# A change to a kernel

A Trainium2 kernel in raw Bass for eight cores. Each change is traced through the code before it is run; then its result is given, and at the end why.

## The inputs

From the reference program:

~~~python
D_MODEL = 1024
BATCH = 16
SEQ = 4096
DEPTH = 1
POOL_GROUPS = 4
POOL_WINDOWS = (2, 4, 8, 16)
POOL_WIDTH = D_MODEL // 2
POOL_GROUP_DIM = POOL_WIDTH // POOL_GROUPS
N_HEADS = 8
QK_NOPE_DIM = 128
QK_ROPE_DIM = 64
V_DIM = 128
Q_LORA = D_MODEL // 4
KV_LORA = D_MODEL // 8
QK_DIM = QK_NOPE_DIM + QK_ROPE_DIM
ROPE_THETA = 10000.0
Q_BLOCK = 128
D_FF = 4 * D_MODEL
EPS = 1e-6
IN_COLS = POOL_WIDTH + Q_LORA + KV_LORA + QK_ROPE_DIM + 2 * D_MODEL
SPLITS = tuple(np.cumsum([POOL_WIDTH, Q_LORA, KV_LORA, QK_ROPE_DIM, D_MODEL]).tolist())
def setup_inputs(seed: int = 0) -> dict:
    key = jax.random.key(seed)
    ks = jax.random.split(key, 24)
    L, D = DEPTH, D_MODEL
    def w(k, shape, fan_in):
        return jax.random.normal(k, shape, jnp.float32) * fan_in ** -0.5
    def gain(k, shape):
        return 1.0 + 0.01 * jax.random.normal(k, shape, jnp.float32)
    x = jax.random.normal(ks[0], (BATCH, SEQ, D), jnp.float32)
    offsets = jax.random.randint(ks[1], (BATCH, 1), 0, 1024, jnp.int32)
    positions = (jnp.arange(SEQ, dtype=jnp.int32)[None, :] + offsets).astype(jnp.int32)
    return {
        "x": x,
        "positions": positions,
        "g_mix": gain(ks[2], (L, D)),
        "w_in": w(ks[3], (L, D, IN_COLS), D),
        "b_gate": 0.01 * jax.random.normal(ks[4], (L, 2 * D), jnp.float32),
        "pool_w": w(ks[5], (L, POOL_GROUPS, POOL_GROUP_DIM, POOL_GROUP_DIM), POOL_GROUP_DIM),
        "pool_scale": gain(ks[6], (L, POOL_WIDTH)),
        "w_pool_proj": w(ks[7], (L, POOL_WIDTH, D), POOL_WIDTH),
        "g_q": gain(ks[8], (L, Q_LORA)),
        "w_uq": w(ks[9], (L, Q_LORA, N_HEADS * QK_DIM), Q_LORA),
        "g_kv": gain(ks[10], (L, KV_LORA)),
        "w_ukv": w(ks[11], (L, KV_LORA, N_HEADS * (QK_NOPE_DIM + V_DIM)), KV_LORA),
        "w_attn_proj": w(ks[12], (L, N_HEADS * V_DIM, D), N_HEADS * V_DIM),
        "w_out": w(ks[13], (L, D, D), D),
        "g_mlp": gain(ks[14], (L, D)),
        "w_mlp_in": w(ks[15], (L, D, D_FF), D),
        "w_mlp_out": w(ks[16], (L, D_FF, D), D_FF),
        "g_final": gain(ks[17], (D,)),
    }
~~~

## The kernel

This version passes the check below. Parts that the changes do not touch are left out, as marked.

~~~python
import math
import numpy as np
import concourse.bass as bass
import concourse.mybir as mybir
from concourse.bass_utils import run_bass_kernel_spmd
F32 = mybir.dt.float32
BF16 = mybir.dt.bfloat16
I32 = mybir.dt.int32
U8 = mybir.dt.uint8
ALU = mybir.AluOpType
AF = mybir.ActivationFunctionType
D = 1024
T = 512
NH = 8
NP = NH // 2
EPS = 1e-6
SCALE = 1.0 / math.sqrt(192.0)
NSLOT = 5
N_CORES = 8
C_GMIX, C_GMLP, C_GFIN, C_PSC, C_GQ, C_GKV, C_BG, C_INVF, C_SGN, C_EPS, NCOL = 0, 8, 16, 24, 28, 30, 31, 47, 48, 49, 50
HOST_PIECES = ([("z", i) for i in range(4)] + [("g", i) for i in range(8)] + [("wqr", 0)]
               + [("wo", i) for i in range(4)] + [("w1", i) for i in range(16)] + [("w2", i) for i in range(16)])
MADE_PIECES = [("wqa", 0)] + [("wpp", i) for i in range(2)] + [("wvo", i) for i in range(4)]
WSC = {p: i for i, p in enumerate(HOST_PIECES + MADE_PIECES)}
ZSETS = [[4, 5], [6, 7], [0, 1], [2, 3]]
ZORDER = [4, 5, 6, 7, 0, 1, 2, 3]
def lhs_piece(W, colsets):
    K = W.shape[0]
    kc = K // 128
    out = np.zeros((128, 2048), np.float32)
    blocks = [W[:, cs].reshape(kc, 128, 128).transpose(1, 0, 2) for cs in colsets]
    arr = np.stack(blocks, axis=1).reshape(128, -1)
    out[:, : arr.shape[1]] = arr
    return out
def host_prep(inp):
# ... lines 36 to 51 left out
    for kind, i in HOST_PIECES:
# ... lines 53 to 70 left out
    wpp = np.ascontiguousarray(f(inp["w_pool_proj"])[0].reshape(4, 128, 1024).transpose(1, 0, 2)).reshape(128, 4096)
# ... lines 72 to 88 left out
    invcnt = np.tile((1.0 / np.arange(1, 17, dtype=np.float32))[None, :], (128, 1)).astype(np.float32)
    return dict(wst=wst, A1=A1, A2=A2, A3=A3, A4=A4, poolwt=poolwt, wpp=wpp, cols=cols, ident=ident, tri=tri,
                invcnt=invcnt)
def build(nseq=2, nch=8):
    S_LEN = nch * T
    NTOK = nseq * S_LEN
    NCHUNK = nseq * nch
    nc = bass.Bass("TRN2", target_bir_lowering=False)
    x_d = nc.dram_tensor("x", [NCHUNK, 128, 8 * T], F32, kind="ExternalInput").ap()
    pos_d = nc.dram_tensor("pos", [1, NTOK], I32, kind="ExternalInput").ap()
    wst_d = nc.dram_tensor("wst", [len(HOST_PIECES), 128, 2048], F32, kind="ExternalInput").ap()
    A1_d = nc.dram_tensor("A1", [128, 2048], F32, kind="ExternalInput").ap()
    A2_d = nc.dram_tensor("A2", [128, 1024], F32, kind="ExternalInput").ap()
    A3_d = nc.dram_tensor("A3", [128, 1024], F32, kind="ExternalInput").ap()
    A4_d = nc.dram_tensor("A4", [128, 8192], F32, kind="ExternalInput").ap()
    poolwt_d = nc.dram_tensor("poolwt", [128, 512], F32, kind="ExternalInput").ap()
    wpp_d = nc.dram_tensor("wpp", [128, 4096], F32, kind="ExternalInput").ap()
    cols_d = nc.dram_tensor("cols", [128, NCOL], F32, kind="ExternalInput").ap()
    ident_d = nc.dram_tensor("ident", [128, 128], F32, kind="ExternalInput").ap()
    tri_d = nc.dram_tensor("tri", [128, 128], F32, kind="ExternalInput").ap()
    invcnt_d = nc.dram_tensor("invcnt", [128, 16], F32, kind="ExternalInput").ap()
    out_d = nc.dram_tensor("out", [NCHUNK, 128, 8 * T], F32, kind="ExternalOutput").ap()
    wsc_d = nc.dram_tensor("wsc", [len(WSC), 128, 2048], BF16).ap()
    ctxs = []
    def sb(name, shape, dt):
        cm = nc.sbuf_tensor(name, shape, dt)
        ctxs.append(cm)
        return cm.__enter__()
    def ps(name, shape, dt):
        cm = nc.psum_tensor(name, shape, dt)
        ctxs.append(cm)
        return cm.__enter__()
    def sem(name):
        cm = nc.semaphore("s_" + name)
        ctxs.append(cm)
        return cm.__enter__()
    ring = sb("ring", [128, NSLOT * 2048], BF16)
    X = [sb("X%d" % i, [128, 8, T], F32) for i in range(2)]
    hT1 = sb("hT1", [128, 8, T], BF16)
    hT2 = sb("hT2", [128, 8, T], BF16)
    fTu = sb("fT", [128, 32768], U8)
# ... lines 130 to 136 left out
    PTu = sb("PT", [128, 8192], U8)
    esu = sb("esum", [128, 8192], U8)
    oru = sb("osb_rs", [128, 8192], U8)
    oT = sb("oT", [128, 8, T], BF16)
    rbufu = sb("rbuf", [128, 6144], U8)
# ... lines 142 to 145 left out
    onesf = sb("onesf", [128, 128], F32)
# ... lines 147 to 156 left out
    banks = [psS[:, i, :] for i in range(4)] + [psO[:, i, :] for i in range(2)] + [psJ[:, i, :] for i in range(2)]
    def V(t, off, nbytes, dt):
        return t[:, off:off + nbytes].bitcast(dt)
# ... lines 160 to 166 left out
    wppf = V(fTu, 16384, 16384, F32).rearrange("p (g n) -> p g n", g=4)
# ... lines 168 to 170 left out
    PT = [V(PTu, 2048 * i, 2048, BF16).rearrange("p (e t) -> p e t", e=2) for i in range(4)]
    NPT = 4
# ... lines 173 to 175 left out
    esum = [V(esu, 4096 * i, 4096, F32).rearrange("p (e t) -> p e t", e=2) for i in range(2)]
# ... lines 177 to 190 left out
    A3s = hT2[:, 6:8, :].rearrange("p a (b c) -> p (a b) c", c=128)
    A4b = X[1][:].rearrange("p a t -> p (a t)").bitcast(BF16)
    A4s = A4b.rearrange("p (h n) -> p h n", h=8)
    made = [V(rbufu, 0, 4096, BF16), hT2[:, 0:4, :].rearrange("p a t -> p (a t)")]
    zdst = [uT[:, g, 16:528] for g in range(4)] + [cq[:, 0, :], cq[:, 1, :], ckv, kr]
    def col(i):
        return cols[:, i:i + 1]
    class Eng:
        def __init__(self, e):
            self.e, self.met, self.held = e, {}, None
        def wait_ge(self, sem, val):
            if val <= self.met.get(sem.name, 0):
                return
            self.met[sem.name] = val
            if self.held:
                self.e.wait_ge(*self.held)
            self.held = (sem, val)
        def flush(self):
            if self.held:
                self.e.wait_ge(*self.held)
            self.held = None
            return self.e
        def go(self, ins):
            held, self.held = self.held, None
            if held:
                ins._wait_ge(*held)
            return ins
    pe, dve, act, pool, sp = Eng(nc.tensor), Eng(nc.vector), Eng(nc.scalar), Eng(nc.gpsimd), Eng(nc.sync)
    xsem, osem, psem = sem("x"), sem("out"), sem("pos")
    x0sem = [sem("x0_%d" % q) for q in range(4)]
    rsem = [sem("ring%d" % s) for s in range(NSLOT)]
    MADE = [("wpp", 0), ("wvo", 0), ("wvo", 1), ("wpp", 1), ("wvo", 2), ("wvo", 3)]
    msem = {p: sem("w_%s%d" % p) for p in MADE_PIECES}
    rcast, wback = [sem("cast%d" % i) for i in range(NSLOT)], [sem("back%d" % i) for i in range(NSLOT)]
    s_cols, s_inv, s_ident, s_tri, s_poolw, s_wppf = [sem(n) for n in
# ... lines 226 to 228 left out
    s_wqam, s_wqae, s_wpsc = sem("wqa_mm"), sem("wqa_ev"), sem("wpp_scaled")
    s_mm, s_mD, s_mA = sem("made_mm"), sem("made_evD"), sem("made_evA")
# ... lines 231 to 235 left out
    kts, krd = sem("kt"), sem("kr")
    qamm, qaA, qaD = sem("qabs_mm"), sem("qabs_evA"), sem("qabs_evD")
    qrmm, qre, rts, qrs = sem("qr_mm"), sem("qr_ev"), sem("rt"), sem("qr")
    krsw, qrsw = sem("kr_swap"), sem("qr_swap")
    halos, pst, dadd, dxt, dhc = [sem(n) for n in ("halo_in", "pooled", "pool_add", "pool_edge", "halo_out")]
    msk, smm, exps, pvmm, esad, finmm, fln, frc, ocA, ocD, ots = [sem(n) for n in
        ("mask", "s_mm", "exp", "pv_mm", "esum", "fin_mm", "fin_ln", "fin_rec", "o_evA", "o_evD", "oT")]
    gpl, gvo, gtt, yts = sem("gp_mm"), sem("gv_mm"), sem("gate_mul"), sem("yT")
    womm, woad = sem("wo_mm"), sem("x_add")
    n1sq, n1ad, n1mm, n1ln, n1rs, n1h = [sem("n1_" + n) for n in ("sq", "add", "mm", "ln", "rstd", "h")]
# ... lines 246 to 249 left out
    NKB = [4 * (ci % nch) + 4 for ci in range(NCHUNK)]
    NU = [NP * n for n in NKB]
    U0 = [sum(NU[:ci]) for ci in range(NCHUNK + 1)]
    TAIL = (8, 24)
    NPM = 2
    def masked(ci, u):
        p, kb = divmod(u, NKB[ci])
        b = kb - (NKB[ci] - 4)
        return 4 * NP * (ci - NPM) + 4 * p + b + 1 if b >= 0 and ci >= NPM else 0
    def mlp_upto(ci, u):
        return 8 + (504 - sum(TAIL)) * (u + 1) // NU[ci] if 1 <= ci < NCHUNK else 0
    def mlp1_done(m):
        return min(m, 256) // 8
    def mlp2_done(m):
        return max(m - 256, 0) // 32
    def sums_after(ci):
        out = {}
        for p in range(1, NP):
            out.setdefault(p * NKB[ci] + (0 if NKB[ci] == 4 else 2), []).append(("f", p - 1))
        if ci + 1 < NCHUNK:
            u = NU[ci] // 4 + (2 if NKB[ci] == 4 else 4)
            assert u not in out
            out[u] = [("n", 0)]
        return out
    def slot_items(ci):
        out = [("s", 0), ("s", 1)]
        for u in range(0, NU[ci], 2):
            if u + 2 < NU[ci]:
                out += [("s", u + 2), ("s", u + 3)]
            out += AFTER[ci].get(u, [])
        return out + [("f", NP - 1)]
    AFTER = [sums_after(ci) for ci in range(NCHUNK)]
    ITEMS = [slot_items(ci) for ci in range(NCHUNK)]
    SLOT = [{it: k % 2 for k, it in enumerate(ITEMS[ci])} for ci in range(NCHUNK)]
# ... lines 284 to 286 left out
    P1BANK = {j: k % 8 for k, j in enumerate(P1JOBS)}
    WOBANK = [0, 1, 2, 3, 4, 6, 7, 5]
    NFBANK = 5
    PIECES = []
    for ci in range(NCHUNK + 1):
        if ci < NCHUNK:
            PIECES += [(ci, "z", i) for i in range(4)] + [(ci, "g", i) for i in range(4)] + [(ci, "wqr", 0), (ci, "g", 4)]
            PIECES += [(ci, "wqa", 0)] + [(ci, "g", i) for i in range(5, 8)]
        if ci >= 1:
            PIECES += [(ci, "w1", i) for i in range(16)] + [(ci, "w2", i) for i in range(16)]
        if ci < NCHUNK:
            PIECES += [(ci, "wpp", 0), (ci, "wvo", 0), (ci, "wvo", 1), (ci, "wpp", 1), (ci, "wvo", 2), (ci, "wvo", 3)]
            PIECES += [(ci, "wo", i) for i in range(4)]
    PAT = {p: g for g, p in enumerate(PIECES)}
    FIRST = {}
# ... lines 302 to 304 left out
    CAST = set(FIRST.values())
    BACKS = [sum(1 for q in range(g % NSLOT, g + 1, NSLOT) if q in CAST) for g in range(len(PIECES))]
    def landed(g):
        s = g % NSLOT
        return (rcast[s], 16 * BACKS[g]) if g in CAST else (rsem[s], 16 * (g // NSLOT + 1 - BACKS[g]))
    def z_out(n, ci):
        return (zD, 4 * ci + n // 2 + 1) if n % 2 == 0 else (zA, 4 * ci + n // 2 + 1)
    def qabs_out(h, ci):
        return (qaA, 4 * ci + h // 2 + 1) if h % 2 == 0 else (qaD, 4 * ci + h // 2 + 1)
    def ft_out(fc, ci):
        return fsq, 32 * ci + fc + 1
    def piece_free(g):
        ci, kind, i = PIECES[g]
# ... lines 318 to 334 left out
    def load_x_norm(ci):
        if ci >= 3:
            sp.wait_ge(osem, 16 * (ci - 2))
        if ci == 1:
            sp.wait_ge(n1h, 8)
        if ci == 2:
            sp.wait_ge(s_mm, 24)
        sp.flush().dma_start(out=X[max(ci - 1, 0) % 2][:].rearrange("p a t -> p (a t)"), in_=x_d[ci]).then_inc(xsem, 16)
    def load_x_residual(ci):
        if ci + 1 < NCHUNK:
            sp.wait_ge(n1h, 8 * (ci + 2))
        else:
            sp.wait_ge(osem, 16 * (ci - 1))
        sp.flush().dma_start(out=X[ci % 2][:].rearrange("p a t -> p (a t)"), in_=x_d[ci]).then_inc(xsem, 16)
    def x_norm_in(ci):
        return xsem, 16 * (2 * ci - 1)
    def x_residual_in(ci):
        return xsem, 16 * (2 * ci + 2 if ci + 1 < NCHUNK else 2 * NCHUNK - 1)
    def load_pos(ci):
        if ci >= 1:
            sp.wait_ge(yts, 8 * ci)
        sp.flush().dma_start(out=posi, in_=pos_d[0:1, ci * T:(ci + 1) * T].partition_broadcast(128)).then_inc(psem, 16)
    def store_last():
        ci = NCHUNK - 1
        for q in range(4):
            sp.wait_ge(nfo, 8 * ci + 2 * q + 2)
            sp.flush().dma_start(out=out_d[ci][:, 1024 * q:1024 * (q + 1)],
                                 in_=X[ci % 2][:, 2 * q:2 * q + 2, :].rearrange("p a t -> p (a t)")).then_inc(osem, 16)
    def store(ci):
        sp.wait_ge(nfo, 8 * ci + 8)
        sp.flush().dma_start(out=out_d[ci], in_=X[ci % 2][:].rearrange("p a t -> p (a t)")).then_inc(osem, 16)
    def slot_free(eng, g):
        if g >= NSLOT:
            eng.wait_ge(*piece_free(g - NSLOT))
            if g - NSLOT in CAST:
                eng.wait_ge(wback[g % NSLOT], 16 * BACKS[g - NSLOT])
    def load_piece(g):
        s = g % NSLOT
        p = PIECES[g][1:]
        slot_free(sp, g)
        if p in msem:
            sp.wait_ge(msem[p], 16)
        else:
            sp.wait_ge(wback[FIRST[p] % NSLOT], 16 * BACKS[FIRST[p]])
        sp.flush().dma_start(out=ring[:, s * 2048:(s + 1) * 2048], in_=wsc_d[WSC[p]]).then_inc(rsem[s], 16)
    def cast_piece(g):
        s = g % NSLOT
        slot_free(pool, g)
        pool.flush().dma_start(out=ring[:, s * 2048:(s + 1) * 2048], in_=wst_d[HOST_PIECES.index(PIECES[g][1:])]
                               ).then_inc(rcast[s], 16)
    def write_back(g):
        s = g % NSLOT
        sp.wait_ge(*landed(g))
        sp.flush().dma_start(out=wsc_d[WSC[PIECES[g][1:]]], in_=ring[:, s * 2048:(s + 1) * 2048]).then_inc(wback[s], 16)
    def swap_key(ci):
        sp.wait_ge(*z_out(3, ci))
        if ci:
            sp.wait_ge(kts, 2 * ci)
        sp.flush().dma_start(out=krs[0:96, :], in_=kr[32:128, :]).then_inc(krsw, 16)
        sp.flush().dma_start(out=krs[96:128, :], in_=kr[0:32, :]).then_inc(krsw, 16)
    def swap_queries(ci):
        sp.wait_ge(qre, 4 * ci + 4)
        sp.wait_ge(cqns, 2 * ci + 2)
        sp.wait_ge(ckvns, ci + 1)
        for b in range(4):
            o, i = 32 * b, 32 * (b + 1 - 2 * (b % 2))
            sp.flush().dma_start(out=qsw[o:o + 32], in_=qf[i:i + 32]).then_inc(qrsw, 16)
    def write_made(n):
        sp.wait_ge(s_mD, 2 * n + 2)
        sp.wait_ge(s_mA, 2 * n + 2)
        sp.flush().dma_start(out=wsc_d[WSC[MADE[n]]], in_=made[n % 2]).then_inc(msem[MADE[n]], 16)
    def sp_program():
        for q in range(4):
            nc.sync.dma_start(out=X[0][:, 2 * q:2 * q + 2, :].rearrange("p a t -> p (a t)"),
                              in_=x_d[0][:, 1024 * q:1024 * (q + 1)]).then_inc(x0sem[q], 16)
        nc.sync.dma_start(out=cols[:], in_=cols_d[:, :]).then_inc(s_cols, 16)
        nc.sync.dma_start(out=invcnt[:], in_=invcnt_d[:, :]).then_inc(s_inv, 16)
        load_pos(0)
        for g, (ci, kind, i) in enumerate(PIECES):
            if ci == 0 and kind == "wqr":
                sp.wait_ge(s_wqae, 4)
                sp.flush().dma_start(out=wsc_d[WSC[("wqa", 0)]], in_=V(rbufu, 0, 4096, BF16)).then_inc(msem[("wqa", 0)], 16)
            if ci == 0 and (kind, i) in MADE:
                n = MADE.index((kind, i))
                if n == 0:
                    load_x_norm(1)
                    sp.wait_ge(pst, 4)
                    sp.wait_ge(krd, 1)
                    sp.wait_ge(qamm, 8)
                    sp.flush().dma_start(out=wppf, in_=wpp_d.rearrange("p (g n) -> p g n", g=4)).then_inc(s_wppf, 16)
                write_made(n)
            if g in CAST:
                write_back(g)
            else:
                load_piece(g)
            if (ci, kind, i) == (0, "wvo", 1):
                load_x_residual(0)
            if (kind, i) == ("z", 3) and 1 <= ci < NCHUNK - 1:
                load_x_norm(ci + 1)
            if 1 <= ci < NCHUNK and (kind, i) == ("w2", 8):
                load_x_residual(ci)
            if (kind, i) == ("z", 0) and ci >= 1:
                load_pos(ci)
            if (kind, i) == ("z", 2) and ci >= 2:
                store(ci - 2)
            if kind == "wqr":
                swap_key(ci)
            if (kind, i) == ("g", 7):
                swap_queries(ci)
        store(NCHUNK - 2)
        store_last()
        nc.sync.wait_ge(osem, 16 * (NCHUNK + 3))
    freed_by = {}
    def take(b, gives):
        if b in freed_by:
            pe.wait_ge(*freed_by[b])
        freed_by[b] = gives
    def piece(ci, kind, i):
        g = PAT[(ci, kind, i)]
        s = g % NSLOT
        pe.wait_ge(*landed(g))
        return ring[:, s * 2048:(s + 1) * 2048]
    def chain(b, lhs, rhs, done, ready=None):
        n = len(lhs)
        for k in range(n):
            if ready:
                pe.wait_ge(*ready(k))
            ins = pe.go(nc.tensor.matmul(out=banks[b], lhsT=lhs[k], rhs=rhs[k], start=(k == 0), stop=(k == n - 1)))
        ins.then_inc(done, 1)
    def pe_z(ci, n):
        zp, j = divmod(n, 2)
        b = P1BANK[("z", n)]
        take(b, z_out(n, ci))
        rv = piece(ci, "z", zp).rearrange("p (j k m) -> p j k m", j=2, k=8)
        chain(b, [rv[:, j, kc, :] for kc in range(8)], [hT1[:, kc, :] for kc in range(8)], zmm,
              lambda k: (n1h, 8 * ci + k + 1))
    def pe_gate(ci, n):
        b = P1BANK[("g", n)]
        take(b, (gev, 16 * ci + n + 1))
        gv = piece(ci, "g", n // 2).rearrange("p (j k m) -> p j k m", j=2, k=8)
        chain(b, [gv[:, n % 2, kc, :] for kc in range(8)], [hT1[:, kc, :] for kc in range(8)], gmm)
    def pe_n1_sum(ci, b):
        pe.wait_ge(s_const, 1)
        chain(b, [onesb[:]] * 4, [sqS[:, k, :] for k in range(4)], n1mm, lambda k: (n1ad, 4 * ci + k + 1))
    def pe_n2_sum(ci):
        b = P1BANK[("n2", 0)]
        take(b, (n2ln, ci + 1))
        chain(b, [onesb[:]] * 8, [sqB[:, kc, :] for kc in range(8)], n2mm, lambda k: (n2sq, 4 * ci + k // 2 + 1))
    def pe_nf_sum(ci, b):
        take(b, (nfln, ci + 1))
        chain(b, [onesb[:]] * 4, [sqS[:, k, :] for k in range(4)], nfmm, lambda k: (nfad, 4 * ci + k + 1))
    def pe_latent_sums(ci):
        for i, sl in enumerate(((0, 1), (2,))):
            b = P1BANK[("ss", i)]
            take(b, (lnq, 2 * ci + i + 1))
            pe.wait_ge(sqs, 2 * ci + i + 1)
            chain(b, [onesb[:] for _ in sl], [sq[:, k, :] for k in sl], ssqmm)
    def pe_ktrans(ci):
        c = ci % nch
        b = P1BANK[("kt", 0)]
        take(b, (ckvt, ci + 1))
        pe.wait_ge(ckvns, ci + 1)
        for i in range(4):
            ins = pe.go(nc.tensor.transpose(out=banks[b].bitcast(BF16)[:, i * 128:(i + 1) * 128],
                        in_=ckvnT[:, c * T + i * 128:c * T + (i + 1) * 128], identity=identb[:]))
        ins.then_inc(ktr, 1)
    def pe_qabs(ci):
        wv = piece(ci, "wqa", 0).rearrange("p (k h c) -> p k h c", k=2, h=8)
        pe.wait_ge(cqns, 2 * ci + 2)
        for h in range(NH):
            b = P1BANK[("qa", h)]
            take(b, qabs_out(h, ci))
            chain(b, [wv[:, rc, h, :] for rc in range(2)], [cqnT[:, rc, :] for rc in range(2)], qamm)
    def pe_qr(ci):
        wv = piece(ci, "wqr", 0)[:, 0:1024].rearrange("p (j k m) -> p j k m", j=4, k=2)
        pe.wait_ge(cqns, 2 * ci + 2)
        for j in range(4):
            b = P1BANK[("qr", j)]
            take(b, (qre, 4 * ci + j + 1))
            chain(b, [wv[:, j, rc, :] for rc in range(2)], [cqnT[:, rc, :] for rc in range(2)], qrmm)
    def pe_mlp(ci, m):
        if m < 256:
# ... lines 517 to 524 left out
            if kc == 7:
                ins.then_inc(m1mm, 1)
        else:
            d, kc = divmod(m - 256, 32)
# ... lines 529 to 538 left out
    def pe_attention(ci):
        c = ci % nch
        nkb = NKB[ci]
        u0 = U0[ci]
        def scores(u):
# ... lines 544 to 551 left out
            if u == 0:
                pe.wait_ge(krd, ci + 1)
                pe.wait_ge(ckvt, ci + 1)
                pe.wait_ge(s_const, 3)
# ... lines 556 to 564 left out
        def rotary(u):
            p, kb = divmod(u, nkb)
            off = max(0, kb - 4 * c) * 128
            b = 2 * SLOT[ci][("s", u)]
            for e in range(2):
                ins = pe.go(nc.tensor.matmul(out=banks[b + e][:, off:512],
                            lhsT=kr2[64 * e:64 * e + 64, kb * 128:(kb + 1) * 128],
                            rhs=qr[64 * e:64 * e + 64, p, off:512], start=False, stop=True))
            ins.then_inc(smm, 1)
        def row_sums(p):
            b = 2 * SLOT[ci][("f", p)]
            for e in range(2):
                take(b + e, (fln, NP * ci + p + 1))
            pe.wait_ge(s_const, 2)
            pe.wait_ge(esad, u0 + (p + 1) * nkb)
            for e in range(2):
                ins = pe.go(nc.tensor.matmul(out=banks[b + e], lhsT=onesf[:], rhs=esum[p % 2][:, e, :], start=True,
                            stop=True))
            ins.then_inc(finmm, 1)
        def between(u):
            for kind, i in AFTER[ci].get(u, ()):
                if kind == "f":
                    row_sums(i)
                else:
                    b = 2 * SLOT[ci][("n", 0)]
                    take(b, (n1ln, ci + 2))
                    take(b + 1, (n1ln, ci + 2))
                    pe_n1_sum(ci + 1, b)
        scores(0)
        scores(1)
        for u in range(NU[ci]):
# ... lines 596 to 605 left out
            if kb == 0:
                take(4, (ocA, NP * ci + p + 1))
                take(5, (ocD, NP * ci + p + 1))
            pe.wait_ge(exps, u0 + u + 1)
            if masked(ci, u):
                pe.wait_ge(msk, masked(ci, u))
            for e in range(2):
                ins = pe.go(nc.tensor.matmul(out=banks[4 + e][:, off:512], lhsT=ckvtok[:, kb, :],
                            rhs=PT[(u0 + u) % NPT][:, e, off:512], start=(kb == 0), stop=(kb == nkb - 1)))
            ins.then_inc(pvmm, 1)
            if u % 2 == 0:
                between(u)
# ... lines 618 to 626 left out
    def pe_gate_phase(ci):
        for mc in range(8):
            b0, b1 = 2 * (mc % 4), 2 * (mc % 4) + 1
            wpv = piece(ci, "wpp", mc // 4).rearrange("p (j g m) -> p j g m", j=4, g=4)
            take(b0, (gtt, 16 * ci + 2 * mc + 1))
            chain(b0, [wpv[:, mc % 4, g, :] for g in range(4)], [pooledT[:, g, :] for g in range(4)], gpl)
            wvv = piece(ci, "wvo", mc // 2).rearrange("p (j h m) -> p j h m", j=2, h=8)
            take(b1, (gtt, 16 * ci + 2 * mc + 2))
            pe.wait_ge(ots, NP * ci + NP)
            chain(b1, [wvv[:, mc % 2, h, :] for h in range(8)], [oT[:, h, :] for h in range(8)], gvo)
        if ci >= 1:
            pe_nf_sum(ci - 1, NFBANK)
    def pe_wout(ci):
        for d in range(8):
            wv = piece(ci, "wo", d // 2).rearrange("p (j k m) -> p j k m", j=2, k=8)
            take(WOBANK[d], (woad, 8 * ci + d + 1))
            for k in range(8):
                pe.wait_ge(yts, 8 * ci + k + 1)
                ins = pe.go(nc.tensor.matmul(out=banks[WOBANK[d]], lhsT=wv[:, d % 2, k, :], rhs=yT[:, k, :], start=(k == 0),
                            stop=(k == 7)))
            ins.then_inc(womm, 1)
    def pe_wqa():
        pe.wait_ge(s_A1, 16)
        pe.wait_ge(s_A2, 16)
        for n in range(4):
            rc, hg = divmod(n, 2)
            b = P1BANK[("g", n)]
            take(b, (s_wqae, n + 1))
            for i in range(4):
                ins = pe.go(nc.tensor.matmul(out=banks[b][:, i * 128:(i + 1) * 128],
                            lhsT=A1s[:, hg * 4 + i, rc * 128:(rc + 1) * 128], rhs=A2s[:, hg * 4 + i, :],
                            start=True, stop=True))
            ins.then_inc(s_wqam, 1)
    def made_out(n):
        return (s_mD, n // 2 + 1) if n % 2 == 0 else (s_mA, n // 2 + 1)
    def pe_made(n):
        (kind, q), r = MADE[n // 4], n % 4
# ... lines 664 to 670 left out
        else:
            pe.wait_ge(s_A3, 16)
            for e in range(2):
                h = 2 * r + e
                pe.wait_ge(s_A4[h // 2], 16)
                ins = pe.go(nc.tensor.matmul(out=banks[b][:, e * 256:(e + 1) * 256], lhsT=A3s[:, h, :],
                            rhs=A4s[:, h, q * 256:(q + 1) * 256], start=True, stop=True))
        ins.then_inc(s_mm, 1)
    def made_evict(n):
        (kind, q), r = MADE[n // 4], n % 4
        out = made[(n // 4) % 2]
        if kind == "wpp":
            return (out.rearrange("p (j g m) -> p j g m", j=4, g=4)[:, :, r, :],
                    banks[6 + n % 2].rearrange("p (j m) -> p j m", j=4))
        return (out.rearrange("p (j h m) -> p j h m", j=2, h=8)[:, :, 2 * r:2 * r + 2, :],
                banks[6 + n % 2].rearrange("p (e j m) -> p j e m", e=2, j=2))
    def made_after(ci, u):
        return range(2 * (u - 4), 2 * (u - 4) + 2) if ci == 0 and u >= 4 else ()
    def pe_program():
        take(0, (n1ln, 1))
        pe_n1_sum(0, 0)
        pe.wait_ge(s_ident, 16)
        for ci in range(NCHUNK):
            for n in range(5):
                pe_z(ci, n)
            if ci >= 1:
                pe_n2_sum(ci - 1)
            for n in range(5, 8):
                pe_z(ci, n)
            pe_latent_sums(ci)
            if ci == 0:
                pe_wqa()
            for n in range(8):
                pe_gate(ci, n)
            pe_qr(ci)
            for n in range(8, 10):
                pe_gate(ci, n)
            pe_ktrans(ci)
            pe_qabs(ci)
            for n in range(10, 16):
                pe_gate(ci, n)
            pe_attention(ci)
            pe_gate_phase(ci)
            pe_wout(ci)
        pe_n2_sum(NCHUNK - 1)
        for m in range(512):
            pe_mlp(NCHUNK - 1, m)
        pe_nf_sum(NCHUNK - 1, 0)
    def act_z(ci, n):
        zi = ZORDER[n]
        if zi < 4:
            act.wait_ge(halos, ci + 1)
        act.wait_ge(zmm, 8 * ci + n + 1)
        act.go(nc.scalar.activation(out=zdst[zi], in_=banks[P1BANK[("z", n)]], func=AF.Copy)).then_inc(zA, 1)
    def act_gate(ci, n):
        mc, i = divmod(n, 2)
        if ci == 0:
            act.wait_ge(s_bgh, 1)
        else:
            act.wait_ge(gtt, 16 * ci)
        act.wait_ge(gmm, 16 * ci + n + 1)
        act.go(nc.scalar.activation(out=gts[:, 8 * i + mc, :], in_=banks[P1BANK[("g", n)]], func=AF.Tanh,
               scale=0.5, bias=bgh[:, 8 * i + mc:8 * i + mc + 1])).then_inc(gev, 1)
    def act_rstd(src, mm, k, ln, rs_):
        act.wait_ge(mm, k + 1)
        act.go(nc.scalar.activation(out=rstdn[:], in_=src, func=AF.Ln, scale=1.0 / D, bias=col(C_EPS))).then_inc(ln, 1)
        act.wait_ge(ln, k + 1)
        act.go(nc.scalar.activation(out=rstdn[:], in_=rstdn[:], func=AF.Exp, scale=-0.5)).then_inc(rs_, 1)
    def act_n2_squares(ci):
        for k in range(4):
            act.wait_ge(woad, 8 * ci + 2 * k + 2)
            act.go(nc.scalar.activation(out=sqB[:, 2 * k:2 * k + 2, :], in_=X[ci % 2][:, 2 * k:2 * k + 2, :],
                   func=AF.Square)).then_inc(n2sq, 1)
    def act_nf_squares(ci):
        for k in range(4):
            act.wait_ge(m2ad, 8 * ci + 2 * k + 2)
            if 4 * ci + k:
                act.wait_ge(nfad, 4 * ci + k)
            act.wait_ge(n1ad, 4 * min(ci + 3, NCHUNK))
            act.go(nc.scalar.activation(out=sqF, in_=X[ci % 2][:, 2 * k:2 * k + 2, :],
                   func=AF.Square)).then_inc(nfsq, 1)
    def act_relu(ci, fc):
        if fc >= 3:
            act.wait_ge(*ft_out(fc - 3, ci))
        act.wait_ge(m1mm, 32 * ci + fc + 1)
        act.go(nc.scalar.activation(out=rbuf[fc % 3], in_=banks[6 + fc % 2], func=AF.Relu)).then_inc(rel, 1)
    def act_n1_square(ci, k):
        act.wait_ge(*(x_norm_in(ci) if ci else (x0sem[k], 16)))
        if ci >= 3:
            act.wait_ge(nfad, 4 * (ci - 2))
        if 4 * ci + k:
            act.wait_ge(n1ad, 4 * ci + k)
        act.go(nc.scalar.activation(out=sqF, in_=X[max(ci - 1, 0) % 2][:, 2 * k:2 * k + 2, :],
               func=AF.Square)).then_inc(n1sq, 1)
    def act_attention(ci):
        c = ci % nch
        nkb = NKB[ci]
        u0 = U0[ci]
        def exponential(u):
            off = max(0, u % nkb - 4 * c) * 128
            b = 2 * SLOT[ci][("s", u)]
            if u0 + u >= NPT:
                act.wait_ge(pvmm, u0 + u + 1 - NPT)
                act.wait_ge(esad, u0 + u + 1 - NPT)
            act.wait_ge(smm, u0 + u + 1)
            act.go(nc.scalar.activation(out=PT[(u0 + u) % NPT][:, :, off:512], in_=psS[:, b:b + 2, off:512],
                   func=AF.Exp, scale=SCALE)).then_inc(exps, 1)
        def reciprocal(p):
            n = NP * ci + p
            b = 2 * SLOT[ci][("f", p)]
            if n >= 1:
                act.wait_ge(ots, n)
            act.wait_ge(finmm, n + 1)
            act.go(nc.scalar.activation(out=rs, in_=psS[:, b:b + 2, :], func=AF.Ln)).then_inc(fln, 1)
            act.wait_ge(fln, n + 1)
            act.go(nc.scalar.activation(out=rs, in_=rs, func=AF.Exp, scale=-1.0)).then_inc(frc, 1)
        exponential(0)
        exponential(1)
        for u in range(NU[ci]):
# ... lines 790 to 805 left out
            if kb == nkb - 1:
                n = NP * ci + p
                if n >= 1:
                    act.wait_ge(ots, n)
                act.wait_ge(pvmm, u0 + u + 1)
                act.go(nc.scalar.activation(out=osb[:, 0, :], in_=banks[4], func=AF.Copy)).then_inc(ocA, 1)
            for n in made_after(ci, u):
                if n % 2:
                    if n >= 8:
                        act.wait_ge(msem[MADE[n // 4 - 2]], 16)
                    act.wait_ge(s_mm, n + 1)
                    out, bank = made_evict(n)
                    act.go(nc.scalar.activation(out=out, in_=bank, func=AF.Copy)).then_inc(s_mA, 1)
        reciprocal(NP - 1)
    def act_program():
# ... lines 821 to 824 left out
        for ci in range(NCHUNK):
# ... lines 826 to 829 left out
            if ci:
                act.wait_ge(ots, NP * ci)
            act.go(nc.scalar.activation(out=sq[:, 0:2, :], in_=cq[:, :, :], func=AF.Square)).then_inc(sqs, 1)
            act.wait_ge(zD, 4 * ci + 2)
# ... lines 834 to 882 left out
    def dve_h(dst, ci, xb, k, gcol, done):
        dve.go(nc.vector.scalar_tensor_tensor(out=dst[:, k, :], in0=X[xb][:, k, :], scalar=col(gcol + k),
               in1=rstdn[:], op0=ALU.mult, op1=ALU.mult)).then_inc(done, 1)
    def dve_z(ci, n):
        zi = ZORDER[n]
        if zi < 4:
            dve.wait_ge(halos, ci + 1)
        dve.wait_ge(zmm, 8 * ci + n + 1)
        dve.go(nc.vector.tensor_copy(out=zdst[zi], in_=banks[P1BANK[("z", n)]])).then_inc(zD, 1)
# ... lines 892 to 909 left out
        dve.go(nc.vector.scalar_tensor_tensor(out=pooledT[:, g, :], in0=src[:, 16:528], scalar=1.0 / w,
               in1=uT[:, g, 16:528], op0=ALU.mult, op1=ALU.subtract)).then_inc(pst, 1)
# ... lines 912 to 922 left out
        dve.go(nc.vector.tensor_copy(out=halo[:, 16 * g:16 * (g + 1)], in_=uT[:, g, 512:528])).then_inc(dhc, 1)
    def dve_qr(ci):
        dve.wait_ge(qrsw, 64 * (ci + 1))
        for j in range(5):
            if j < 4:
                dve.go(nc.vector.tensor_tensor(out=qf[:, j, :], in0=qf[:, j, :], in1=tc_, op=ALU.mult)).then_inc(rts, 1)
                dve.go(nc.vector.tensor_tensor(out=qsw[:, j, :], in0=qsw[:, j, :], in1=ts_, op=ALU.mult)).then_inc(rts, 1)
            if j:
                dve.wait_ge(rts, 8 * ci + 2 * j)
                dve.go(nc.vector.tensor_tensor(out=qr[:, j - 1, :], in0=qf[:, j - 1, :], in1=qsw[:, j - 1, :],
                       op=ALU.add)).then_inc(qrs, 1)
    def dve_mlp_square(ci, fc):
        dve.wait_ge(rel, 32 * ci + fc + 1)
        dve.go(nc.vector.tensor_tensor(out=fT[:, fc, :], in0=rbuf[fc % 3], in1=rbuf[fc % 3], op=ALU.mult
               )).then_inc(fsq, 1)
    def dve_mlp_add(ci, d):
        Xd = X[ci % 2][:, d, :]
        dve.wait_ge(m2mm, 16 * ci + 2 * d + 2)
        dve.go(nc.vector.tensor_tensor(out=Xd, in0=banks[6 + d % 2], in1=Xd, op=ALU.add)).then_inc(m2ad, 1)
    def dve_nf(ci, k):
        dve.wait_ge(nfrs, ci + 1)
        dve.wait_ge(m2ad, 8 * ci + k + 1)
        dve_h(X[ci % 2], ci, ci % 2, k, C_GFIN, nfo)
    def dve_n1_add(ci, k):
        if ci >= 3:
            dve.wait_ge(nfmm, ci - 2)
        if ci:
            dve.wait_ge(n1mm, ci)
        dve.wait_ge(n1sq, 4 * ci + k + 1)
        dve.go(nc.vector.tensor_tensor(out=sqS[:, k, :], in0=sqF[:, 0, :], in1=sqF[:, 1, :], op=ALU.add)).then_inc(n1ad, 1)
    def dve_nf_add(ci, k):
        dve.wait_ge(n1mm, min(ci + 3, NCHUNK))
        if ci:
            dve.wait_ge(nfmm, ci)
        dve.wait_ge(nfsq, 4 * ci + k + 1)
        dve.go(nc.vector.tensor_tensor(out=sqS[:, k, :], in0=sqF[:, 0, :], in1=sqF[:, 1, :], op=ALU.add)).then_inc(nfad, 1)
    def dve_y(ci, mc):
        dve.wait_ge(gtt, 16 * ci + 2 * mc + 2)
        dve.go(nc.vector.tensor_tensor(out=yT[:, mc, :], in0=t12[mc % 2][0], in1=t12[mc % 2][1], op=ALU.add)
               ).then_inc(yts, 1)
    def dve_attention(ci):
        c = ci % nch
        nkb = NKB[ci]
        u0 = U0[ci]
        u_n1 = NU[ci] // 4 + (4 if nkb == 4 else 6)
        u_fin = 3 if nkb == 4 else 5
        def normalise(p):
            n = NP * ci + p
            dve.wait_ge(ocA, n + 1)
            dve.wait_ge(ocD, n + 1)
            dve.wait_ge(frc, n + 1)
            dve.go(nc.vector.tensor_tensor(out=oT[:, 2 * p:2 * p + 2, :], in0=osb, in1=rs, op=ALU.mult)).then_inc(ots, 1)
        def mlp(m0, m1):
            for fc in range(mlp1_done(m0), mlp1_done(m1)):
                dve_mlp_square(ci - 1, fc)
            for d in range(mlp2_done(m0), mlp2_done(m1)):
                dve_mlp_add(ci - 1, d)
        for u in range(NU[ci]):
            p, kb = divmod(u, nkb)
            off = max(0, kb - 4 * c) * 128
            es, pt = esum[p % 2], PT[(u0 + u) % NPT]
            dve.wait_ge(exps, u0 + u + 1)
            if masked(ci, u):
                dve.wait_ge(msk, masked(ci, u))
            if kb == 0:
                if NP * ci + p >= 2:
                    dve.wait_ge(finmm, NP * ci + p - 1)
                dve.go(nc.vector.tensor_copy(out=es, in_=pt)).then_inc(esad, 1)
            else:
                dve.wait_ge(esad, u0 + u)
                dve.go(nc.vector.tensor_tensor(out=es[:, :, off:512], in0=es[:, :, off:512], in1=pt[:, :, off:512],
                       op=ALU.add)).then_inc(esad, 1)
            if 1 <= u < 5 and ci + 1 < NCHUNK:
                dve_n1_add(ci + 1, u - 1)
            if p >= 1 and kb == u_fin:
                normalise(p - 1)
            mlp(mlp_upto(ci, u - 1) if u else 0, mlp_upto(ci, u))
            if kb == nkb - 1:
                n = NP * ci + p
                if n >= 1:
                    dve.wait_ge(ots, n)
                dve.wait_ge(pvmm, u0 + u + 1)
                dve.go(nc.vector.tensor_copy(out=osb[:, 1, :], in_=banks[5])).then_inc(ocD, 1)
            for n in made_after(ci, u):
                if n % 2 == 0:
                    if n >= 8:
                        dve.wait_ge(msem[MADE[n // 4 - 2]], 16)
                    elif n == 0:
                        dve.wait_ge(msem[("wqa", 0)], 16)
                    dve.wait_ge(s_mm, n + 1)
                    out, bank = made_evict(n)
                    dve.go(nc.vector.tensor_copy(out=out, in_=bank)).then_inc(s_mD, 1)
            if ci == 0 and u == 2:
                dve.wait_ge(s_wppf, 16)
                for g in range(4):
                    dve.go(nc.vector.tensor_scalar(out=wppb[:, g, :], in0=wppf[:, g, :], scalar1=col(C_PSC + g),
# ... lines 1019 to 1026 left out
    def dve_program():
        nc.vector.memset(onesb[:], 1.0).then_inc(s_const, 1)
        nc.vector.memset(onesf[:], 1.0).then_inc(s_const, 1)
        dve.wait_ge(s_cols, 16)
        dve.go(nc.vector.tensor_scalar(out=bgh[:], in0=cols[:, C_BG:C_BG + 16], scalar1=0.5, scalar2=None,
# ... lines 1032 to 1039 left out
        dve.go(nc.vector.tensor_scalar(out=maskb[:], in0=trib[:], scalar1=-1.0, scalar2=30000.0, op0=ALU.add,
               op1=ALU.mult)).then_inc(s_const, 1)
        for e in range(2):
            dve.go(nc.vector.tensor_copy(out=tri2[:, e, :], in_=trib[:])).then_inc(s_const, 1)
        for ci in range(NCHUNK):
# ... lines 1045 to 1124 left out
            for d in range(8):
# ... lines 1126 to 1128 left out
                dve.go(nc.vector.scalar_tensor_tensor(out=Xd, in0=banks[WOBANK[d]], scalar=0.5, in1=Xd, op0=ALU.mult,
                       op1=ALU.add)).then_inc(woad, 1)
                if ci and 1 <= d < 5:
                    dve_nf(ci - 1, 2 * d - 2)
# ... lines 1133 to 1145 left out
    def pool_masks(ci):
        for u in range(NU[ci]):
            if masked(ci, u):
                off = 128 * (masked(ci, u) - 1) % 512
                d = PT[(U0[ci] + u) % NPT][:, :, off:off + 128]
                pool.wait_ge(s_const, 5)
                pool.wait_ge(exps, U0[ci] + u + 1)
                pool.go(nc.gpsimd.tensor_tensor(out=d, in0=d, in1=tri2[:], op=ALU.mult)).then_inc(msk, 1)
    def pool_program():
        pool.go(nc.gpsimd.memset(ap=uT[:, :, 0:16], constant=0.0)).then_inc(halos, 1)
        pool.wait_ge(x0sem[3], 16)
        for g, (ci, kind, i) in enumerate(PIECES):
            if ci == 0 and g in CAST:
# ... lines 1159 to 1161 left out
                                         (s_A1, hT2[:, 0:4, :].rearrange("p a t -> p (a t)"), A1_d[:, :]),
                                         (s_A2, hT2[:, 4:6, :].rearrange("p a t -> p (a t)"), A2_d[:, :])):
                        nc.gpsimd.dma_start(out=out, in_=in_).then_inc(s_, 16)
                if g == 13:
                    nc.gpsimd.dma_start(out=V(rbufu, 4096, 1024, BF16), in_=poolwt_d[:, :]).then_inc(s_poolw, 16)
                    nc.gpsimd.dma_start(out=hT2[:, 6:8, :].rearrange("p a t -> p (a t)"), in_=A3_d[:, :]).then_inc(s_A3, 16)
                    for q in range(4):
                        nc.gpsimd.dma_start(out=A4b[:, 2048 * q:2048 * (q + 1)], in_=A4_d[:, 2048 * q:2048 * (q + 1)]
                                            ).then_inc(s_A4[q], 16)
        for ci in range(1, NCHUNK):
# ... lines 1172 to 1192 left out
_CACHE = {}
def kernel(**inputs):
    x = np.asarray(inputs["x"], np.float32)
    pos = np.asarray(inputs["positions"], np.int32)
    B, SL, _ = x.shape
    nseq = B // N_CORES
    nch = SL // T
# ... lines 1200 to 1216 left out
~~~

## The check

Each version is built for the chip and then run in the instruction-level simulator with its race detector on. The run must end, and the outputs must be finite and agree with the reference within bounds. A version can fail by a data race, a semaphore race, a deadlock, NaN or inf, wrong values, a read of memory that it has not written, or a refusal by the build. The simulator fills memory that was never written with NaN and refuses most reads of bytes that still belong to an earlier tile. The race detector takes semaphore waits and drains, with what follows from them, as order. Queue order serves between TensorE's matmuls and transposes, except in the row-tile case below; on another engine it does not order a compute instruction's write after an earlier compute instruction's read, whatever the distance. It also counts as data races, when nothing orders them, two engines on one PSUM bank and 32-partition quadrant, reads included; two matmuls from different row tiles of one tiling mode into one bank and quadrant; and two Pool instructions in which different Q7 cores both read or both write the same 16 partitions, the cores being counted from each operand's start partition. A wait on an engine's compute instruction covers its earlier compute instructions. Most reads of SBUF or PSUM bytes last written under another tensor's name are refused, padding included.

## Change 1, to the kernel above

~~~diff
--- before.py
+++ after.py
@@ -191,7 +191,7 @@
     A3s = hT2[:, 6:8, :].rearrange("p a (b c) -> p (a b) c", c=128)
     A4b = X[1][:].rearrange("p a t -> p (a t)").bitcast(BF16)
     A4s = A4b.rearrange("p (h n) -> p h n", h=8)
-    made = [V(rbufu, 0, 4096, BF16), hT2[:, 0:4, :].rearrange("p a t -> p (a t)")]
+    made = [V(fTu, o, 4096, BF16) for o in (8192, 12288, 16384, 20480, 24576, 28672)]
     zdst = [uT[:, g, 16:528] for g in range(4)] + [cq[:, 0, :], cq[:, 1, :], ckv, kr]
     def col(i):
         return cols[:, i:i + 1]
@@ -219,7 +219,6 @@
     xsem, osem, psem = sem("x"), sem("out"), sem("pos")
     x0sem = [sem("x0_%d" % q) for q in range(4)]
     rsem = [sem("ring%d" % s) for s in range(NSLOT)]
-    MADE = [("wpp", 0), ("wvo", 0), ("wvo", 1), ("wpp", 1), ("wvo", 2), ("wvo", 3)]
     msem = {p: sem("w_%s%d" % p) for p in MADE_PIECES}
     rcast, wback = [sem("cast%d" % i) for i in range(NSLOT)], [sem("back%d" % i) for i in range(NSLOT)]
     s_cols, s_inv, s_ident, s_tri, s_poolw, s_wppf = [sem(n) for n in
@@ -238,8 +237,8 @@
     qrmm, qre, rts, qrs = sem("qr_mm"), sem("qr_ev"), sem("rt"), sem("qr")
     krsw, qrsw = sem("kr_swap"), sem("qr_swap")
     halos, pst, dadd, dxt, dhc = [sem(n) for n in ("halo_in", "pooled", "pool_add", "pool_edge", "halo_out")]
-    msk, smm, exps, pvmm, esad, finmm, fln, frc, ocA, ocD, ots = [sem(n) for n in
-        ("mask", "s_mm", "exp", "pv_mm", "esum", "fin_mm", "fin_ln", "fin_rec", "o_evA", "o_evD", "oT")]
+    esfo, msk, smm, exps, pvmm, esad, finmm, fln, frc, ocA, ocD, ots = [sem(n) for n in
+        ("esum_fold", "mask", "s_mm", "exp", "pv_mm", "esum", "fin_mm", "fin_ln", "fin_rec", "o_evA", "o_evD", "oT")]
     gpl, gvo, gtt, yts = sem("gp_mm"), sem("gv_mm"), sem("gate_mul"), sem("yT")
     womm, woad = sem("wo_mm"), sem("x_add")
     n1sq, n1ad, n1mm, n1ln, n1rs, n1h = [sem("n1_" + n) for n in ("sq", "add", "mm", "ln", "rstd", "h")]
@@ -251,6 +250,10 @@
     NU = [NP * n for n in NKB]
     U0 = [sum(NU[:ci]) for ci in range(NCHUNK + 1)]
     TAIL = (8, 24)
+    ESN = []
+    for ci in range(NCHUNK):
+        for u in range(NU[ci]):
+            ESN.append((ESN[-1] if ESN else 0) + (0 if u % NKB[ci] == 1 and ci % nch else 1))
     NPM = 2
     def masked(ci, u):
         p, kb = divmod(u, NKB[ci])
@@ -287,15 +290,17 @@
     P1BANK = {j: k % 8 for k, j in enumerate(P1JOBS)}
     WOBANK = [0, 1, 2, 3, 4, 6, 7, 5]
     NFBANK = 5
+    MADE = [("wpp", 0), ("wvo", 0), ("wvo", 1), ("wpp", 1), ("wvo", 2), ("wvo", 3)]
     PIECES = []
     for ci in range(NCHUNK + 1):
         if ci < NCHUNK:
             PIECES += [(ci, "z", i) for i in range(4)] + [(ci, "g", i) for i in range(4)] + [(ci, "wqr", 0), (ci, "g", 4)]
-            PIECES += [(ci, "wqa", 0)] + [(ci, "g", i) for i in range(5, 8)]
+            PIECES += [(ci, "wqa", 0)] if ci else []
+            PIECES += [(ci, "g", i) for i in range(5, 8)]
         if ci >= 1:
             PIECES += [(ci, "w1", i) for i in range(16)] + [(ci, "w2", i) for i in range(16)]
         if ci < NCHUNK:
-            PIECES += [(ci, "wpp", 0), (ci, "wvo", 0), (ci, "wvo", 1), (ci, "wpp", 1), (ci, "wvo", 2), (ci, "wvo", 3)]
+            PIECES += [(ci,) + p for p in MADE] if ci else []
             PIECES += [(ci, "wo", i) for i in range(4)]
     PAT = {p: g for g, p in enumerate(PIECES)}
     FIRST = {}
@@ -339,6 +344,7 @@
             sp.wait_ge(n1h, 8)
         if ci == 2:
             sp.wait_ge(s_mm, 24)
+            sp.wait_ge(woad, 1)
         sp.flush().dma_start(out=X[max(ci - 1, 0) % 2][:].rearrange("p a t -> p (a t)"), in_=x_d[ci]).then_inc(xsem, 16)
     def load_x_residual(ci):
         if ci + 1 < NCHUNK:
@@ -402,7 +408,7 @@
     def write_made(n):
         sp.wait_ge(s_mD, 2 * n + 2)
         sp.wait_ge(s_mA, 2 * n + 2)
-        sp.flush().dma_start(out=wsc_d[WSC[MADE[n]]], in_=made[n % 2]).then_inc(msem[MADE[n]], 16)
+        sp.flush().dma_start(out=wsc_d[WSC[MADE[n]]], in_=made[n]).then_inc(msem[MADE[n]], 16)
     def sp_program():
         for q in range(4):
             nc.sync.dma_start(out=X[0][:, 2 * q:2 * q + 2, :].rearrange("p a t -> p (a t)"),
@@ -414,21 +420,20 @@
             if ci == 0 and kind == "wqr":
                 sp.wait_ge(s_wqae, 4)
                 sp.flush().dma_start(out=wsc_d[WSC[("wqa", 0)]], in_=V(rbufu, 0, 4096, BF16)).then_inc(msem[("wqa", 0)], 16)
-            if ci == 0 and (kind, i) in MADE:
-                n = MADE.index((kind, i))
-                if n == 0:
-                    load_x_norm(1)
-                    sp.wait_ge(pst, 4)
-                    sp.wait_ge(krd, 1)
-                    sp.wait_ge(qamm, 8)
-                    sp.flush().dma_start(out=wppf, in_=wpp_d.rearrange("p (g n) -> p g n", g=4)).then_inc(s_wppf, 16)
-                write_made(n)
+            if (ci, kind, i) == (0, "wo", 0):
+                load_x_norm(1)
+                sp.wait_ge(pst, 4)
+                sp.wait_ge(krd, 1)
+                sp.wait_ge(qamm, 8)
+                sp.flush().dma_start(out=wppf, in_=wpp_d.rearrange("p (g n) -> p g n", g=4)).then_inc(s_wppf, 16)
             if g in CAST:
                 write_back(g)
             else:
                 load_piece(g)
-            if (ci, kind, i) == (0, "wvo", 1):
+            if (ci, kind, i) == (0, "wo", 3):
                 load_x_residual(0)
+                for n in range(6):
+                    write_made(n)
             if (kind, i) == ("z", 3) and 1 <= ci < NCHUNK - 1:
                 load_x_norm(ci + 1)
             if 1 <= ci < NCHUNK and (kind, i) == ("w2", 8):
@@ -449,7 +454,16 @@
         if b in freed_by:
             pe.wait_ge(*freed_by[b])
         freed_by[b] = gives
+    def made_done(n):
+        pe.wait_ge(s_mD, 2 * n + 2)
+        pe.wait_ge(s_mA, 2 * n + 2)
     def piece(ci, kind, i):
+        if ci == 0 and kind == "wqa":
+            pe.wait_ge(s_wqae, 4)
+            return V(rbufu, 0, 4096, BF16)
+        if ci == 0 and (kind, i) in MADE:
+            made_done(MADE.index((kind, i)))
+            return made[MADE.index((kind, i))]
         g = PAT[(ci, kind, i)]
         s = g % NSLOT
         pe.wait_ge(*landed(g))
@@ -463,6 +477,9 @@
         ins.then_inc(done, 1)
     def pe_z(ci, n):
         zp, j = divmod(n, 2)
+        if ci == 1:
+            for p in MADE:
+                pe.wait_ge(msem[p], 16)
         b = P1BANK[("z", n)]
         take(b, z_out(n, ci))
         rv = piece(ci, "z", zp).rearrange("p (j k m) -> p j k m", j=2, k=8)
@@ -493,6 +510,8 @@
         c = ci % nch
         b = P1BANK[("kt", 0)]
         take(b, (ckvt, ci + 1))
+        if ci == 0:
+            pe.wait_ge(s_ident, 16)
         pe.wait_ge(ckvns, ci + 1)
         for i in range(4):
             ins = pe.go(nc.tensor.transpose(out=banks[b].bitcast(BF16)[:, i * 128:(i + 1) * 128],
@@ -576,9 +595,10 @@
             for e in range(2):
                 take(b + e, (fln, NP * ci + p + 1))
             pe.wait_ge(s_const, 2)
-            pe.wait_ge(esad, u0 + (p + 1) * nkb)
+            pe.wait_ge(esfo, 2 * (NP * ci + p) + 2)
             for e in range(2):
-                ins = pe.go(nc.tensor.matmul(out=banks[b + e], lhsT=onesf[:], rhs=esum[p % 2][:, e, :], start=True,
+                h = slice(64 * e, 64 * e + 64)
+                ins = pe.go(nc.tensor.matmul(out=banks[b + e], lhsT=onesf[h, :], rhs=esum[p % 2][h, e, :], start=True,
                             stop=True))
             ins.then_inc(finmm, 1)
         def between(u):
@@ -678,7 +698,7 @@
         ins.then_inc(s_mm, 1)
     def made_evict(n):
         (kind, q), r = MADE[n // 4], n % 4
-        out = made[(n // 4) % 2]
+        out = made[n // 4]
         if kind == "wpp":
             return (out.rearrange("p (j g m) -> p j g m", j=4, g=4)[:, :, r, :],
                     banks[6 + n % 2].rearrange("p (j m) -> p j m", j=4))
@@ -689,7 +709,6 @@
     def pe_program():
         take(0, (n1ln, 1))
         pe_n1_sum(0, 0)
-        pe.wait_ge(s_ident, 16)
         for ci in range(NCHUNK):
             for n in range(5):
                 pe_z(ci, n)
@@ -771,7 +790,7 @@
             b = 2 * SLOT[ci][("s", u)]
             if u0 + u >= NPT:
                 act.wait_ge(pvmm, u0 + u + 1 - NPT)
-                act.wait_ge(esad, u0 + u + 1 - NPT)
+                act.wait_ge(esad, ESN[u0 + u - NPT])
             act.wait_ge(smm, u0 + u + 1)
             act.go(nc.scalar.activation(out=PT[(u0 + u) % NPT][:, :, off:512], in_=psS[:, b:b + 2, off:512],
                    func=AF.Exp, scale=SCALE)).then_inc(exps, 1)
@@ -811,8 +830,6 @@
                 act.go(nc.scalar.activation(out=osb[:, 0, :], in_=banks[4], func=AF.Copy)).then_inc(ocA, 1)
             for n in made_after(ci, u):
                 if n % 2:
-                    if n >= 8:
-                        act.wait_ge(msem[MADE[n // 4 - 2]], 16)
                     act.wait_ge(s_mm, n + 1)
                     out, bank = made_evict(n)
                     act.go(nc.scalar.activation(out=out, in_=bank, func=AF.Copy)).then_inc(s_mA, 1)
@@ -984,12 +1001,14 @@
             dve.wait_ge(exps, u0 + u + 1)
             if masked(ci, u):
                 dve.wait_ge(msk, masked(ci, u))
-            if kb == 0:
-                if NP * ci + p >= 2:
-                    dve.wait_ge(finmm, NP * ci + p - 1)
+            if kb == min(c, 1) and NP * ci + p >= 2:
+                dve.wait_ge(finmm, NP * ci + p - 1)
+            if kb == 0 and c == 0:
                 dve.go(nc.vector.tensor_copy(out=es, in_=pt)).then_inc(esad, 1)
-            else:
-                dve.wait_ge(esad, u0 + u)
+            elif kb == 1 and c:
+                dve.go(nc.vector.tensor_tensor(out=es, in0=PT[(u0 + u - 1) % NPT], in1=pt, op=ALU.add)).then_inc(esad, 1)
+            elif kb:
+                dve.wait_ge(esad, ESN[u0 + u] - 1)
                 dve.go(nc.vector.tensor_tensor(out=es[:, :, off:512], in0=es[:, :, off:512], in1=pt[:, :, off:512],
                        op=ALU.add)).then_inc(esad, 1)
             if 1 <= u < 5 and ci + 1 < NCHUNK:
@@ -999,16 +1018,17 @@
             mlp(mlp_upto(ci, u - 1) if u else 0, mlp_upto(ci, u))
             if kb == nkb - 1:
                 n = NP * ci + p
+                dve.wait_ge(esad, ESN[u0 + u])
+                for e in range(2):
+                    h, o = slice(64 * e, 64 * e + 64), slice(64 - 64 * e, 128 - 64 * e)
+                    dve.go(nc.vector.tensor_tensor(out=es[h, e, :], in0=es[h, e, :], in1=es[o, e, :], op=ALU.add)
+                           ).then_inc(esfo, 1)
                 if n >= 1:
                     dve.wait_ge(ots, n)
                 dve.wait_ge(pvmm, u0 + u + 1)
                 dve.go(nc.vector.tensor_copy(out=osb[:, 1, :], in_=banks[5])).then_inc(ocD, 1)
             for n in made_after(ci, u):
                 if n % 2 == 0:
-                    if n >= 8:
-                        dve.wait_ge(msem[MADE[n // 4 - 2]], 16)
-                    elif n == 0:
-                        dve.wait_ge(msem[("wqa", 0)], 16)
                     dve.wait_ge(s_mm, n + 1)
                     out, bank = made_evict(n)
                     dve.go(nc.vector.tensor_copy(out=out, in_=bank)).then_inc(s_mD, 1)
@@ -1162,7 +1182,7 @@
                                          (s_A1, hT2[:, 0:4, :].rearrange("p a t -> p (a t)"), A1_d[:, :]),
                                          (s_A2, hT2[:, 4:6, :].rearrange("p a t -> p (a t)"), A2_d[:, :])):
                         nc.gpsimd.dma_start(out=out, in_=in_).then_inc(s_, 16)
-                if g == 13:
+                if g == 12:
                     nc.gpsimd.dma_start(out=V(rbufu, 4096, 1024, BF16), in_=poolwt_d[:, :]).then_inc(s_poolw, 16)
                     nc.gpsimd.dma_start(out=hT2[:, 6:8, :].rearrange("p a t -> p (a t)"), in_=A3_d[:, :]).then_inc(s_A3, 16)
                     for q in range(4):
~~~

### Trace

1. The diff, in order.
- `made`: six 4096-byte views of fTu at 8192 to 32768, replacing views of rbufu and hT2.
- `MADE` moves down; new semaphore `esfo`; new table `ESN`.
- PIECES: `wqa` and the MADE pieces drop out for chunk 0.
- `load_x_norm(2)`: extra wait on `woad` 1.
- `write_made` and `sp_program`: per-piece buffers; the x and wppf loads move to ("wo",0), the write-outs to ("wo",3).
- `piece`: chunk 0 reads `wqa` from rbufu and the made pieces from fTu.
- `pe_z(1)`: waits on every MADE `msem`; the `s_ident` wait moves into `pe_ktrans(0)`.
- `row_sums`: waits on `esfo`, and uses 64-row matmuls on halves of onesf and esum.
- `exponential`: `esad` threshold from ESN. Evictions lose their `msem` waits.
- `dve_attention`: the first two blocks merge into one add when c > 0; a fold of two half-partition adds per head pair.
- Pool: `g == 13` becomes `g == 12`.

2. Do six buffers in fTu collide with wppf, which occupies bytes 16384 to 32768? made[2] to made[5] lie inside it. made[2] is first written for n = 8, at u = 8 of chunk 0. wppf is read at u == 2 by the scaling into wppb. The evictor waits `s_mm, n + 1`, here 9; that follows the wpp product of n = 0, whose inputs come from wppb. The wait inside `pe_made` is in lines left out, so the exact `s_wpsc` threshold is not visible. What else lived at bytes 8192 to 16384 is also left out. No printed line shows a clash.

3. Do later writers of fTu overrun the made pieces? The write-outs finish with `msem` 16, and `pe_z(1, n)` waits on all six before its matmul. z evictions of chunk 1 wait on `zmm` 8 + n + 1, hence come after that. The PE gate-phase reads precede `pe_z(1)` in the PE queue, where matmuls complete in order. Halo writes for chunk 1 and the exact place of uT are left out. The MLP squares of chunk 0 run during attention 1, later still.

4. Is `wqa` complete when read from rbufu? `pe.wait_ge(s_wqae, 4)` covers all four evictions. The next printed writer of rbufu 0:4096 is `act_relu` of chunk 0's MLP, in chunk 1. That MLP's inputs need chunk 0's attention, after `pe_qabs(0)`. The SP write-out of those bytes sets `msem[wqa]`, and `load_piece` waits on it in chunk 1 before the later `wqa` reads.

5. Does the piece numbering hold? Chunk 0 now has z 0..3 at g 0..3, g 0..3 at 4..7, wqr at 8, g 4 at 9 and g 5..7 at 10..12. So `g == 12` is the old `g == 13` piece, ("g",7). The wo pieces become 13..16. BACKS and PAT are computed from the new list. FIRST is partly left out.

6. Can SP block? At ("wo",0) it issues x(1), then the wppf load after `pst` 4, `krd` 1 and `qamm` 8, all before attention. After ("wo",3), `load_x_residual(0)` waits `n1h` 16, reached inside attention 0 once x(1) landed. Then `write_made` waits 2..12 on each eviction semaphore: 24 evictions split evenly give 12 each. `load_x_norm(2)` comes later, and its `woad` 1 follows chunk 0's residual use. No cycle appears.

7. Does ESN agree with the increments? For c = 0 each block adds 1. For c = 1, nkb = 8: kb 0 issues nothing, kb 1 issues the merged add, and kb 2..7 issue one each, giving seven. ESN gives kb 0 one, kb 1 zero and the rest one, also seven. So the threshold for kb 0 and kb 1 is the same value, met by the merged add that reads both PT slots. kb 2 waits `ESN - 1`, the merged add. For block u = 4 of that chunk `exponential` needs ESN of u = 0, supplied once exp of u = 1 is done. No mask touches kb 0 or 1 there, since nkb - 4 is at least 4.

8. Is the esum buffer reuse covered? The first writer waits `finmm, NP * ci + p - 1` at kb 0 for c = 0 and kb 1 otherwise. That is the row sum of pair p - 2, which itself waits on both of its folds. The last block waits `esad, ESN[u0 + u]` before the fold, so the read after write is ordered.

9. Do the 64-row matmuls share a bank? e = 0 reads partitions 0..63 and writes bank b; e = 1 reads 64..127 and writes bank b + 1. Row tiles differ, but so do banks. `esfo` of 2n + 2 covers both folds, and lhsT and rhs start on the same partition in each.

10. Is the fold legal for VectorE? For e = 0, h = 0:64 and o = 64:128. The instruction is `tensor_tensor(out=es[h, e, :], in0=es[h, e, :], in1=es[o, e, :])`, so in0 starts at partition 0 and in1 at 64. For e = 1 they start at 64 and 0. Both inputs are views of `esu`, an SBUF tensor. The Trainium skill's VectorE page states that the compiler back end compares the start partitions of the SBUF inputs of `tensor_tensor` and refuses the instruction, NCC_IBIR297, when they differ. Start partitions 0 and 64 differ, with neither operand in PSUM. The refusal applies to both folds.

11. Could these two hang instead, if they were accepted? The same page holds an instruction whose first input starts in a quadrant other than the last one read. e = 1 begins with quadrant 2 after quadrant 0, so it is held behind e = 0, and the two second inputs occupy different quadrants. Instructions starting at partition 0 are in turn held behind e = 1. A hang of this kind is not indicated.

12. Weighing: the buffer moves, SP order and esad counts close where lines are printed, with some aliasing left out. The fold is emitted for every head pair of every chunk, and its two SBUF inputs never start on the same partition. That is met at build time, before any execution. The forecast is a refusal by the build; the remaining doubt is whether this build path applies that check.

Verdict before the run: the build refuses it (chance of passing: 15 in 100).

### Result

The version passed the check. It also gave the right result on a Trainium2 chip.

## Why change 1 passed

A near version failed with a semaphore race:

~~~text
SemaphoreRace: SP (I-139) increments semaphore 100:s_x from 32 to 48 and is not ordered after DVE (I-2790)'s wait for it >= 32, which can be met by SP (I-103) (incremented it to 32) and also by this update: on hardware the wait may pass after either.
~~~

From that version to this one:

~~~diff
--- before.py
+++ after.py
@@ -345,4 +345,5 @@
         if ci == 2:
             sp.wait_ge(s_mm, 24)
+            sp.wait_ge(woad, 1)
         sp.flush().dma_start(out=X[max(ci - 1, 0) % 2][:].rearrange("p a t -> p (a t)"), in_=x_d[ci]).then_inc(xsem, 16)
     def load_x_residual(ci):
~~~

The narrowest place is the count on `xsem`. In the new SP order `load_x_norm(1)` raises it to 16, `load_x_residual(0)` to 32 and `load_x_norm(2)` to 48. `x_residual_in(0)` evaluates to 32, so VectorE's wait for chunk 0's residual is the `>= 32` of the message; I-103 is very likely the residual load and I-139 the load for chunk 2. The wait line itself is left out.

The message gives the rule: an increment that can also meet a wait must be ordered after that wait or after the increments that the wait counted. With only `sp.wait_ge(s_mm, 24)`, SP knows that TensorE finished the made matmuls, not that VectorE passed its wait or that the residual load had made its increment. `load_pos(1)` waits for `yts` 8, which did not order it either. The added `sp.wait_ge(woad, 1)` waits for VectorE's first `Xd` add, which must follow the residual's arrival. The update to 48 therefore comes after that wait. The cycle does not close on itself: chunk 0's adds need I-103, not I-139.

The starting kernel lacks this wait and passed. On a chip the near version was not run.

The trace in hindsight. Step 10 decided the forecast wrongly. It rightly read `in1=es[o, e, :]` as starting at another partition than `in0`, and rightly reported the skill's NCC_IBIR297 statement, but assumed that this build applies that refusal, a doubt the last step kept. This build raised no such refusal: the fold was built, passed and gave the right result on trn2. Step 11's conclusion stands: the second fold's first input starts in another quadrant than the first fold's, so the second fold is held, and no hang occurred.

Step 6 said "its `woad` 1 follows chunk 0's residual use" and tested it only for deadlock. No step counted `xsem` 16, 32, 48 against `x_residual_in(0)`, or asked why the diff added a wait that the load into X[1] does not need for chunk 0's X[0]. The printed load functions and their SP order would have shown the risk of a later increment meeting an earlier wait. The one fault that the trace did forecast, the refusal, did not occur.

To carry over. When loads that share one counting semaphore are moved, list every total in issue order and check that each later increment is ordered after the waits on earlier totals or after the increments that those waits counted. A skill page's report of a compiler refusal does not by itself show that this build path applies it.
